# A change to a kernel

A Trainium2 kernel in Tile. Each change is traced through the code before it is run; then its result is given, and at the end why.

## The inputs

From the reference program:

~~~python
D_MODEL = 1024
BATCH = 1
SEQ = 256
DEPTH = 2
N_MIXERS = 2
N_POOL_LAYERS = (DEPTH + 1) // 2
N_DN_LAYERS = DEPTH // 2
RMS_EPS = 1e-6
POOL_WINDOWS = (2, 4, 8, 16)
POOL_GROUPS = len(POOL_WINDOWS)
POOL_GROUP_DIM = D_MODEL // POOL_GROUPS
DN_HEAD_DIM = 128
DN_HEADS = D_MODEL // DN_HEAD_DIM
DN_KEY_DIM = DN_HEADS * DN_HEAD_DIM
DN_CONV = 4
DN_CHUNK = 64
DN_IN_DIM = 4 * DN_KEY_DIM + 2 * DN_HEADS
DENSE_FF = 2816
N_EXPERTS = 8
TOP_K = 2
EXPERT_FF = 3584
DEPTH_2 = 1
MEM_LEN = 256
HD = 64
SB_HEADS = 8
FOX_HEADS = 8
MEM_HEADS = 4
MEM_HD = 128
D_SB = SB_HEADS * HD
D_FOX = FOX_HEADS * HD
D_MEM = MEM_HEADS * MEM_HD
N_BRANCH = 3
D_FF = 4 * D_MODEL
BLOCK_Q = 128
EPS = 1e-6
NEG_INF = -1e30
SPLITS = (D_SB, D_SB, D_SB, D_FOX, D_FOX, D_FOX, FOX_HEADS, D_MEM, N_BRANCH * D_MODEL)
D_IN = sum(SPLITS)
_drawn_inputs = setup_inputs
def setup_inputs(seed=0):
    out = dict(first_inputs(seed))
    for name, value in second_inputs(seed + 1).items():
        if name != "x":
            out[name + "_2"] = value
    return out
def setup_inputs(seed=0):
    import zlib
    import numpy as np
    out = dict(_drawn_inputs(seed))
    spreads = {}
    factors = {'g_mix_norm_2': 5.423,
     'g_mem_norm_2': 8.0,
     'g_fox_q_2': 8.0,
     'g_fox_k_2': 8.0,
     'g_mem_q_2': 8.0,
     'g_mem_k_2': 8.0,
     'g_mlp_norm_2': 9.36}
    for name, (base, spread) in spreads.items():
        noise = np.random.default_rng([zlib.crc32(name.encode()), seed]).standard_normal(out[name].shape)
        drawn = base * np.exp(spread * noise) if base else spread * noise
        out[name] = __import__('jax').numpy.asarray(drawn.astype(out[name].dtype))
    for name, factor in factors.items():
        out[name] = (out[name] * factor).astype(out[name].dtype)
    return out
~~~

## The kernel

This version passes the check below. Parts that the changes do not touch are left out, as marked.

~~~python
import math
from contextlib import ExitStack, contextmanager, nullcontext
import numpy as np
import concourse.bass as bass
import concourse.tile as tile
from concourse import mybir
from concourse._compat import with_exitstack
F32 = mybir.dt.float32
F32R = mybir.dt.float32r
BF16 = mybir.dt.bfloat16
I32 = mybir.dt.int32
AF = mybir.ActivationFunctionType
OP = mybir.AluOpType
AX = mybir.AxisListType
PSUM = bass.MemoryType.PSUM
D = 1024
NT = 256
KD = D // 128
FF0 = 2816
# ... lines 20 to 29 stand in the diff
NEG = -1.0e30
HD = 64
OFF_SBQ, OFF_SBK, OFF_SBV = 0, 512, 1024
OFF_FQ, OFF_FK, OFF_FV = 1536, 2048, 2560
OFF_FL, OFF_MQ, OFF_GT = 3072, 3080, 3592
def tblk(name, c0, k=KD, w=128):
    return (name, "t", c0, k, w)
def nrow(name, r0, c0, w, k=1):
    return (name, "n", r0, c0, w, k)
def ffn_units(pairs, up_units, down):
    out = []
    for i in range(pairs + 1):
        if i < pairs:
            out += up_units(i)
        if i:
            out += [nrow(down, 2 * (i - 1) + r, 0, D) for r in range(2)]
    return out
def plan_first():
    u = [nrow("pool_w_in", k, 0, D) for k in range(KD)]
    u += [("pool_w_group", "g", g) for g in range(4)]
    u += ffn_units(11, lambda i: [tblk("ffn_w_gate", (2 * i + r) * 128) for r in range(2)]
                   + [tblk("ffn_w_up", (2 * i + r) * 128) for r in range(2)], "ffn_w_down")
    u += [tblk("dn_w_in", 4096, KD, 16)]
    for c0 in (0, 512):
        u += [nrow("w_mem_kv_2", k, c0, 512, 2) for k in range(0, KD, 2)]
    for p in range(4):
        for part in range(2):
            u += [tblk("dn_w_in", part * 1024 + (2 * p + r) * 128) for r in range(2)]
    for p in range(4):
        for part in range(2, 4):
            u += [tblk("dn_w_in", part * 1024 + (2 * p + r) * 128) for r in range(2)]
# ... lines 61 to 77 stand in the diff
    def nat(c0):
        return [nrow(w, j, c0, 512, 2) for j in range(0, KD, 2)]
    def branch(i, name):
        r = []
        for b in range(0, 8, 2):
            r += [tblk(w, OFF_GT + i * 1024 + (b + j) * 128) for j in range(2)]
            r += [tblk(name, (b + j) * 128, 4) for j in range(2)]
        return r
    for b in range(4):
        u += [tblk(w, OFF_SBQ + b * 128), tblk(w, OFF_SBK + b * 128)]
    u += nat(OFF_SBV)
    for c0 in (OFF_FQ, OFF_FK, OFF_FV, OFF_MQ):
        u += nat(c0)
    u += branch(0, "w_branch_sb_2")
    u += branch(1, "w_branch_fox_2")
    u += branch(2, "w_branch_mem_2")
    u += [nrow("w_out_2", k, 0, D) for k in range(KD)]
    u += ffn_units(16, lambda i: [tblk("w_ff_up_2", (2 * i + r) * 128) for r in range(2)],
                   "w_ff_down_2")
    return u
def unit_cols(u):
    kind = u[1]
    if kind == "t":
        return u[3] * u[4]
    if kind == "n":
        return u[4] * u[5]
    if kind == "g":
        return 512
    return u[5]
def pack_tiles(units, cap, first=()):
    tiles, cur, n = [], [], 0
    for u in units:
        c = unit_cols(u)
        if n + c > (first[len(tiles)] if len(tiles) < len(first) else cap):
            tiles.append((cur, n))
            cur, n = [], 0
# ... lines 114 to 117 left out
def lay_unit(inp, u):
    w = inp[u[0]][0]
    kind = u[1]
    if kind == "t":
        _, _, c0, k, n = u
        return w[:k * 128, c0:c0 + n].reshape(k, 128, n).transpose(1, 0, 2).reshape(128, k * n)
    if kind == "n":
        _, _, r0, c0, n, k = u
# ... lines 126 to 128 left out
    _, _, e, r, c0, n = u
    return w[e, r * 128:(r + 1) * 128, c0:c0 + n]
def lay_stream(inp, units, cap, first=()):
    tiles = pack_tiles(units, cap, first)
# ... lines 133 to 143 left out
def const_cols():
# ... lines 145 to 151 left out
    parts["ones"] = np.ones((128, 128))
    parts["ones2"] = (p // 64 == f // 64)
    parts["negi"] = np.where(p <= f, 0.0, NEG)
    parts["negs"] = np.where(p < f, 0.0, NEG)
    parts["negc"] = np.where(p >= f, 0.0, NEG)
# ... lines 157 to 159 left out
    parts["m1t"] = ((f // 1) == (p // 1) + 1) & ((p // 2) == (f // 2))
    parts["lt8"] = np.broadcast_to((np.arange(8)[None, :] < np.arange(8)[:, None]).reshape(1, 64), (128, 64))
    icnt = np.zeros((128, 8))
    for g, w in enumerate((2, 4, 8, 16)):
        for t in range(2):
# ... lines 165 to 170 stand in the diff
    out = np.zeros((128, 4, 2, 256), np.float32)
    for g, w in enumerate((2, 4, 8, 16)):
        cnt = np.minimum(t + 1, w)
        for sc in range(2):
            d = t - (s + sc * 128)
            out[:, g, sc] = ((d >= 0) & (d < w)) * 1.0 - (d == 0) * cnt
    return out.reshape(128, 2048)
def small_cols(inp):
# ... lines 179 to 183 left out
    parts["fqg"] = np.concatenate([fq, fq]).reshape(128, 1)
    parts["fkg"] = np.concatenate([fk, fk]).reshape(128, 1)
# ... lines 186 to 188 left out
    for n, a in (("dtb", "dn_dt_bias"), ("alog", "dn_a_log"), ("rb", "moe_router_b"), ("bf", "b_forget_2")):
        parts[n] = np.broadcast_to(inp[a][0].reshape(1, 8), (128, 8))
# ... lines 191 to 193 left out
def lay_inputs(inputs):
    inp = {k: np.asarray(v) for k, v in inputs.items()}
    rows = np.stack([inp["norm_mix_g"][0], inp["norm_ffn_g"][0], inp["norm_mix_g"][1], inp["norm_ffn_g"][1],
                     inp["final_norm_g"], inp["pool_scale"][0], inp["g_mem_norm_2"][0],
                     inp["g_mix_norm_2"][0], inp["g_mlp_norm_2"][0]])
    sm = small_cols(inp)
    return {
        "x": np.ascontiguousarray(inp["x"][0]),
        "mem": np.ascontiguousarray(inp["mem_2"][0]),
        "rows": np.ascontiguousarray(rows),
# ... lines 204 to 209 stand in the diff
    }
CH = [(r, c) for r in range(2) for c in range(2)]
# ... lines 212 to 219 stand in the diff
        self.where = []
        for i, (us, n) in enumerate(self.tiles):
            c = 0
            for u in us:
                self.where.append((i, c))
                c += unit_cols(u)
        self.offs = [0]
        for _, n in self.tiles:
            self.offs.append(self.offs[-1] + n)
        self.loaded = {}
        self.next_load = 0
        self.i = 0
        self.spare = spare
    def load(self, pieces=1):
        i = self.next_load
        if i >= len(self.tiles):
            return
        n = self.tiles[i][1]
        r = self.raw.tile([128, self.cap], F32, name="raw")
        step = n // pieces
        for c in range(0, n, step):
            ap = bass.AP(tensor=self.src.tensor, offset=self.src.offset + self.offs[i] * 128 + c,
                         ap=[[n, 128], [1, step]])
# ... lines 243 to 260 stand in the diff
            eng.tensor_tensor(lo[:, :n], raw, hi[:, :n].bitcast(F32), op=OP.subtract)
        return hi, lo
class KB:
    def __init__(self, ctx, tc, I, out):
        self.ctx, self.tc, self.I, self.out = ctx, tc, I, out
        self.nc = tc.nc
        self.r, self.sts, self.sqs = {}, {}, {}
        self.pins = [None, None, 0]
    def pool(self, name, bufs=1, **kw):
        return self.tc.tile_pool(name=name, bufs=bufs, reuse_waits="tile", **kw)
    def setup(self, wsp):
        nc, I = self.nc, self.I
        enter, pool = self.ctx.enter_context, self.pool
        self.cp = enter(pool("consts"))
# ... lines 275 to 281 stand in the diff
            nc.sync.dma_start(self.h[:, c], x[:, c])
        self.g0 = self.row(0)
        cc = const_cols()
        n = sum(v.shape[1] for v in cc.values())
        ct = self.cp.tile([128, n], F32, name="cst")
        nc.sync.dma_start(ct[:, :128], I["cst"][:, :128])
        self.C = {}
        o = 0
        for k, v in cc.items():
            self.C[k] = ct[:, o:o + v.shape[1]]
            o += v.shape[1]
        m = sum(w for _, w in SMALL_COLS)
        st = self.cp.tile([128, m], F32, name="smallc")
        o = 0
# ... lines 296 to 304 stand in the diff
        self.rest = rest
    def start(self):
        self.st.load(self.st.tiles[0][1] // 1024)
        self.hsum(self.h, 0)
        self.hsum(self.h, 1)
    def row(self, i):
        g = self.gp.tile([128, D], F32, name="grow", bufs=2)
        r = self.I["rows"]
        self.nc.sync.dma_start(g, bass.AP(tensor=r.tensor, offset=r.offset + i * D, ap=[[0, 128], [1, D]]))
        return g
    def mm3(self, out, l, r, first, last):
        mm = self.nc.tensor.matmul
        mm(out, l[0], r[0], start=first, stop=False)
        mm(out, l[0], r[1], start=False, stop=False)
        mm(out, l[1], r[0], start=False, stop=last)
    def split_ps(self, hi, lo, ps):
        self.last_hi = self.nc.scalar.copy(hi, ps)
        self.last_lo = self.nc.vector.tensor_tensor(lo, ps, hi.bitcast(F32), op=OP.subtract)
    def hold(self, act, dve, units):
        self.pins = [act, dve, units]
    def first(self, ins, others):
# ... lines 326 to 340 left out
    def behind(self, last=None):
        hi, lo = last or (self.last_hi, self.last_lo)
        with self.tc.issue_after(hi.ins), self.tc.issue_after(lo.ins):
            yield
# ... lines 345 to 347 left out
        V = self.nc.vector
# ... lines 349 to 351 left out
        for _ in range(3):
# ... lines 353 to 357 left out
        V, pool = self.nc.vector, self.sp
# ... lines 359 to 363 left out
        for _ in range(3):
# ... lines 365 to 378 left out
        t = self.sp.tile([128, 1], F32, name="st")
        self.sts[c] = self.nc.vector.scalar_tensor_tensor(t, s[:, 0:1], EPS, s[:, 1:2], op0=OP.add, op1=OP.add)
        (self.r if r is None else r)[c] = self.rsqrt1(t, "r%d" % c)
    def norm_t(self, h, g, pool, ps, dst=None, name="xn", tname="xT", tag="pt", r=None, tpool=None, prio=1000,
               late=(), tight=False):
# ... lines 384 to 387 left out
        hi = (tpool or pool).tile([128, KD, NT], F32R, name=tname + "h")
        lo = (tpool or pool).tile([128, KD, NT], F32R, name=tname + "l")
# ... lines 390 to 399 left out
                        nc.tensor.transpose(p[:, j], xn[:, c, (4 * q + j) * 128:(4 * q + j + 1) * 128], self.C["ident"])
# ... lines 401 to 407 left out
    def lin_t(self, st, xT, out, name, k=KD):
# ... lines 409 to 419 left out
    def small_n(self, st, xT, name, n, pool, ps, tag="pt"):
# ... lines 421 to 430 left out
            nc.tensor.transpose(p[:, c], t[:, cs(c)], self.C["ident"][:n, :n])
        return p
    def lin_n(self, st, xT, acc, name, k=KD, group=4):
        for j in range(0, k, group):
            ws = [st.nxt(name) for _ in range(group)]
# ... lines 436 to 439 left out
    def add_acc(self, acc):
        self.late = []
        for c in range(2):
            with self.soon(1000):
                for n in range(2):
                    s = self.h[:, c, n * 512:(n + 1) * 512]
                    ins = self.nc.vector.tensor_tensor(s, acc[c][n], s, op=OP.add)
# ... lines 447 to 449 left out
    def pool_layer(self, st):
        nc, tc, I = self.nc, self.tc, self.I
        with self.pool("pl", 1) as pl, self.pool("plps", 4, space=PSUM) as ps, \
                self.pool("placc", 1, space=PSUM) as pa:
            xn, xT = self.norm_t(self.h, self.g0, pl, ps)
            acc = self.acc_tiles(pa)
# ... lines 456 to 470 left out
                p = ps.tile([128, 2, NT], F32, name="pt")
# ... lines 472 to 479 left out
            wg = [st.nxt("pool_w_group") for _ in range(4)]
            for c in range(2):
                for q in range(2):
                    p = ps.tile([128, 2, NT], F32, name="pt")
# ... lines 484 to 495 left out
                    hs = self.h[:, c, q * 512:(q + 1) * 512]
                    nc.vector.tensor_tensor(hs, y.rearrange("p a b -> p (a b)"), hs, op=OP.add)
                self.hsum(self.h, c)
    def ffn(self, st, row, pairs, up, down, gate=None, last=False, at=-1, extra=None):
        nc, tc = self.nc, self.tc
        with self.pool("ff", 1) as pl, self.pool("ffps", 4, space=PSUM) as ps, \
                self.pool("ffacc", 1, space=PSUM) as pa:
            sq = self.last_sq
            late = () if gate else self.late
            _, xT = self.norm_t(self.h, self.row(row), pl, ps, late=late, tight=not gate)
# ... lines 506 to 509 left out
                p = ps.tile([128, 2, NT], F32, name="pt")
# ... lines 511 to 519 left out
                    t = pl.tile([128, 2, NT], F32, name="hid", bufs=2)
# ... lines 521 to 558 left out
        nc, C = self.nc, self.C
        mm = nc.tensor.matmul
        V = nc.vector
# ... lines 562 to 567 left out
        nc.scalar.activation(e, e, AF.Exp, scale=-1.0)
        V.tensor_scalar(e, e, 1.0, None, op0=OP.add)
# ... lines 570 to 586 left out
        V.tensor_tensor(ekd, p, gc, op=OP.subtract)
        nc.scalar.activation(ekd, ekd, AF.Exp)
        return beta, gd, gc, ngc, egc, ekd
    def dn_core(self, st, xT, dec, pl, wk, pa, pm):
        nc, C = self.nc, self.C
        mm = nc.tensor.matmul
        V = nc.vector
        beta, gd, gc, ngc, egc, ekd = dec
        def proj(part, hp):
            ps = pa.tile([128, 2, NT], F32, name="pt")
# ... lines 597 to 610 left out
        def normed(part, hp, y):
            p = pm.tile([128, 4, 128], F32, name="pn", bufs=2)
            for i, (r, c) in enumerate(CH):
                nc.tensor.transpose(p[:, i], y[:, r, cs(c)], C["ident"])
# ... lines 615 to 620 left out
            rs = self.rsqrt(s, wk, 4, "l2r")
# ... lines 622 to 625 left out
                nc.tensor.transpose(p[:, r, cs(c)], n[:, i], C["ident"])
# ... lines 627 to 664 left out
        acc = [[pm.tile([128, 512], F32, name="pn", bufs=2) for n in range(2)],
               [pm.tile([128, 512], F32, name="pm%d" % n) for n in range(2)]]
        for hp in range(4):
            o, z = outs[hp]
            p = pa.tile([128, 4, 128], F32, name="pt")
            for i in range(4):
                nc.tensor.transpose(p[:, i], o[:, i], C["ident"])
# ... lines 672 to 674 left out
            ws = [st.nxt("dn_w_out") for _ in range(2)]
# ... lines 676 to 679 left out
        nc, V = self.nc, self.nc.vector
# ... lines 681 to 684 left out
        nc.scalar.activation(e, e, AF.Exp, scale=-1.0)
        V.tensor_scalar(u, e, 1.0, None, op0=OP.add)
        V.tensor_scalar(d, u, -1.0, None, op0=OP.add)
        V.tensor_tensor(d, e, d, op=OP.subtract)
        nc.scalar.activation(e, u, AF.Ln)
        V.reciprocal(u, u)
        V.tensor_tensor(d, d, u, op=OP.mult)
        V.tensor_tensor(e, e, d, op=OP.add)
        V.scalar_tensor_tensor(out, x, 0.0, e, op0=OP.max, op1=OP.add)
    def dn_solve(self, hp, qT, kT, wk, pm, beta, dt):
        nc, C = self.nc, self.C
        mm, V = nc.tensor.matmul, nc.vector
# ... lines 697 to 711 left out
        V.tensor_tensor(QK, p, dt, op=OP.mult)
# ... lines 713 to 715 left out
        V.tensor_tensor(W, b4(C["ident"]), W, op=OP.subtract)
# ... lines 717 to 723 left out
                nc.tensor.transpose(p[:, i], W[:, i], C["ident"])
# ... lines 725 to 738 left out
    def dn_out(self, hp, prep, vT, wk, pm, beta, egc):
        nc, C = self.nc, self.C
        mm, V = nc.tensor.matmul, nc.vector
# ... lines 742 to 746 left out
            nc.tensor.transpose(p[:, i], vT[:, r, cs(c)], C["ident"])
# ... lines 748 to 789 left out
        V.tensor_scalar(s, s, 1.0 / 128, EPS, op0=OP.mult, op1=OP.add)
        rs = self.rsqrt(s, wk, 4, "l2r")
        V.tensor_tensor(o, o, rs[:, :, None].to_broadcast([128, 4, 128]), op=OP.mult)
        return o
    def route(self, pl, rp, ps):
        nc, tc, C, V = self.nc, self.tc, self.C, self.nc.vector
        st = self.st
        mm = nc.tensor.matmul
        g = self.row(3)
        trisb = rp.tile([128, 128], BF16, name="trisb")
        onesb = rp.tile([128, 128], BF16, name="onesb")
        nc.gpsimd.tensor_copy(trisb, C["tris"])
        nc.gpsimd.tensor_copy(onesb, C["ones"])
# ... lines 803 to 808 stand in the diff
                sl = slice(q * 512, (q + 1) * 512)
                ins = V.tensor_tensor(hg[:, c, sl], self.h[:, c, sl], g[:, sl], op=OP.mult)
                if c == 0 and q == 1:
                    self.first(ins, self.late + [self.sts[0]])
                p = ps.tile([128, 4, 128], F32, name="pt")
                for j in range(4):
                    nc.tensor.transpose(p[:, j], hg[:, c, (4 * q + j) * 128:(4 * q + j + 1) * 128], C["ident"])
                copied = nc.scalar.copy(hT[:, 4 * q:4 * q + 4, cs(c)], p)
            if c == 0:
                self.first(copied, [self.sqs[1, 0], self.sqs[1, 1]])
# ... lines 819 to 822 left out
            p = ps.tile([128, NE], F32, name="pt")
# ... lines 824 to 832 left out
        V.tensor_tensor(gt, lb, l1, op=OP.is_gt)
        V.tensor_tensor(eq, lb, l1, op=OP.is_equal)
        V.tensor_tensor(eq, eq, C["lt8"].rearrange("p (a b) -> p a b", a=NE)[:, None].to_broadcast([128, 2, NE, NE]),
                        op=OP.mult)
        V.tensor_tensor(gt, gt, eq, op=OP.add)
        V.tensor_reduce(rank, gt, axis=AX.X, op=OP.add)
        self.sel = pl.tile([128, 2, NE], F32, name="sel")
        selb = rp.tile([128, 2, NE], BF16, name="selb")
        V.tensor_scalar(selb, rank, 2.0, None, op0=OP.is_lt)
        p = ps.tile([128, 3, NE], F32, name="pt")
# ... lines 843 to 847 left out
        self.pos = pl.tile([128, 3, NE], F32, name="pos")
        V.tensor_copy(self.pos, p)
        V.tensor_scalar(self.sel, rank, 2.0, None, op0=OP.is_lt)
        m = rp.tile([128, 2], F32, name="mx")
        V.tensor_reduce(m, lg, axis=AX.X, op=OP.max)
        V.tensor_tensor(lg, lg, m[:, :, None].to_broadcast([128, 2, NE]), op=OP.subtract)
        nc.scalar.activation(lg, lg, AF.Exp)
        self.gates = pl.tile([128, 2, NE], F32, name="gates")
        self.weigh = lg, pl.tile([128, 2], F32, name="sg")
    def gate(self):
        V = self.nc.vector
        lg, m = self.weigh
        V.tensor_tensor(lg, lg, self.sel, op=OP.mult)
        V.tensor_reduce(m, lg, axis=AX.X, op=OP.add)
# ... lines 862 to 871 left out
        _, self.mT = self.norm_t(mem, self.row(6), rp, ps, dst=mem, tname="mT", r=r)
        self.rp = rp
    def memory(self, st, pa, pm):
        nc, C = self.nc, self.C
        acc = [pm.tile([128, 512], F32, name="pn", bufs=2) for _ in range(2)]
        self.heads(self.nat512(st, self.mT, "w_mem_kv_2", acc), 4, C["mkg"], self.mk, self.rp, pa)
        acc = [pm.tile([128, 512], F32, name="pm%d" % i) for i in range(2)]
        for c, p in enumerate(self.nat512(st, self.mT, "w_mem_kv_2", acc)):
            nc.scalar.copy(self.mv[:, c], p)
    def gather(self, e, wk, pt):
        nc, C, V = self.nc, self.C, self.nc.vector
        mm = nc.tensor.matmul
        oh = wk.tile([128, 2, 128], F32, name="oh")
        for c in range(2):
            ins = V.tensor_scalar(oh[:, c], C["iota"], self.pos[:, c, e:e + 1], self.sel[:, c, e:e + 1],
                                  op0=OP.is_equal, op1=OP.mult)
# ... lines 888 to 988 stand in the diff
        with self.pool("b2", 1) as pl, ExitStack() as first:
            px = first.enter_context(self.pool("b2x", 1))
            with self.pool("b2ps", 3, space=PSUM) as pa, self.pool("b2pm", 1, space=PSUM) as pm:
                xT, finish = self.entry(px, pl, pa)
                lf, nF = self.forget(st, xT, pl, pm)
                q, k, v = self.qkv(pl)
                for b in range(4):
                    p = self.pair_t(st, xT, "w_in_2", pa)
                    nc.scalar.activation(q[:, b], p[:, 0], AF.Copy, scale=0.125)
                    nc.scalar.copy(k[:, b], p[:, 1])
# ... lines 999 to 1001 left out
                first.close()
# ... lines 1003 to 1007 left out
    def nat(self, st, xT, pa, t):
        acc = [pa.tile([128, 512], F32, name="pt") for _ in range(2)]
# ... lines 1010 to 1012 left out
    def entry(self, px, pl, ps):
        nc, V = self.nc, self.nc.vector
# ... lines 1015 to 1019 left out
        def scale(eng, c, q):
# ... lines 1021 to 1030 left out
        t1, t2 = [[self.sp.tile([128, 1], F32, name=n) for _ in range(2)] for n in ("st", "st2")]
# ... lines 1032 to 1037 left out
        _, xT = self.norm_t(hg, self.gm, px, ps, r=r2, tpool=pl, prio=0, tight=True)
        self.hold(sq, self.last_xn, 5)
        last = self.last_hi, self.last_lo
# ... lines 1041 to 1047 left out
    def pair_t(self, st, xT, name, pa, k=KD):
        p = pa.tile([128, 2, NT], F32, name="pt")
# ... lines 1050 to 1062 left out
    def heads(self, ps2, n, gain, out, wk, ps, tag="pt", bufs=None):
        nc, V = self.nc, self.nc.vector
# ... lines 1065 to 1076 left out
                nc.tensor.transpose(p[:, j], sq[:, j * 128:(j + 1) * 128], self.C["ident"])
            nc.scalar.activation(out[:, :, cs(c)], p, AF.Copy, scale=gain)
    def forget(self, st, xT, pl, pm):
        nc, C, V = self.nc, self.C, self.nc.vector
        mm = nc.tensor.matmul
# ... lines 1082 to 1094 left out
    def mix(self, st, xT, first, lf, nF, pl, wk, pa, pm):
        nc, C, V = self.nc, self.C, self.nc.vector
# ... lines 1097 to 1101 left out
        raw = pl.tile([128, 2, 2, 512], F32, name="fqk", tag="merged")
# ... lines 1103 to 1128 left out
        self.heads(nat(pl.tile([128, 2, 512], F32, name="mqn", tag="v2", bufs=2)), 4, C["mqg"], mq, wk, pm, tag="pr", bufs=2)
# ... lines 1130 to 1136 left out
        acc = [[pm.tile([128, 512], F32, name="pz", bufs=2) for n in range(2)],
               [pm.tile([128, 512], F32, name="pr", bufs=2) for n in range(2)]]
        for g in range(2):
# ... lines 1140 to 1142 left out
            ws = [st.nxt("w_out_2") for _ in range(4)]
# ... lines 1144 to 1148 left out
        nc, C, V = self.nc, self.C, self.nc.vector
        mm = nc.tensor.matmul
# ... lines 1151 to 1178 left out
    def fox(self, hb, q, k, v, lf, nF, o, wk, pm):
        nc, C, V = self.nc, self.C, self.nc.vector
        mm = nc.tensor.matmul
        po = pm.tile([128, NT], F32, name="po")
        for r in range(2):
# ... lines 1184 to 1211 left out
                nc.tensor.transpose(pT[:, j * 128:(j + 1) * 128], z[:, j * 128:(j + 1) * 128], C["ident"])
            pt = wk.tile([128, 384], F32, name="fxp", tag="s2")
# ... lines 1214 to 1217 left out
    def mematt(self, hh, mq, mk, mv, o, wk, pm):
        nc, C, V = self.nc, self.C, self.nc.vector
        mm = nc.tensor.matmul
# ... lines 1221 to 1226 left out
        V.tensor_reduce(m, pz, axis=AX.X, op=OP.max)
        V.tensor_scalar(m, m, -sc, None, op0=OP.mult)
        z = wk.tile([128, 2, NT], F32, name="mmz", tag="z2")
        for c in range(2):
            nc.scalar.activation(z[:, c], pz[:, c], AF.Exp, bias=m[:, c:c + 1], scale=sc, accum_out=l[:, c:c + 1])
# ... lines 1232 to 1235 left out
        for c in range(2):
            for s in range(2):
                nc.tensor.transpose(pT[:, s, c * 128:(c + 1) * 128], z[:, c, s * 128:(s + 1) * 128], C["ident"])
        pt = wk.tile([128, 2, NT], F32, name="mmp", tag="s2")
        nc.scalar.copy(pt, pT)
        po = pm.tile([128, NT], F32, name="po")
        for s in range(2):
            mm(po, mv[:, s, hh * 128:(hh + 1) * 128], pt[:, s], start=s == 0, stop=s == 1)
# ... lines 1244 to 1250 stand in the diff
            self.overflow(pg, pt, pd)
    def overflow(self, pg, pt, pd):
        nc, C, V = self.nc, self.C, self.nc.vector
        mm = nc.tensor.matmul
        sm = self.stm
        index = {u: i for i, u in enumerate(sm.units)}
# ... lines 1257 to 1267 stand in the diff
        V.tensor_scalar(pos, self.pos[:, 0:2], -128.0, None, op0=OP.add)
        for e in range(NE):
            for c in range(2):
                V.tensor_scalar(oh[:, c], C["iota"], pos[:, c, e:e + 1], self.sel[:, c, e:e + 1],
                                op0=OP.is_equal, op1=OP.mult)
            for q in range(2):
                p = pt.tile([128, 512], F32, name="pt")
                for j in range(4):
                    for c in range(2):
                        mm(p[:, j * 128:(j + 1) * 128], self.hn[:, c, (4 * q + j) * 128:(4 * q + j + 1) * 128],
                           oh[:, c], start=c == 0, stop=c == 1)
                nc.scalar.copy(xg[:, q * 512:(q + 1) * 512], p)
            p = pt.tile([128, 260], F32, name="pt")
            for c in range(2):
                nc.tensor.transpose(p[:, c * 128:(c + 1) * 128], oh[:, c], C["ident"])
# ... lines 1283 to 1314 stand in the diff
                for t in range(2):
                    p = pt.tile([128, 512], F32, name="pt")
                    mm(p, oht[:, t * 128:(t + 1) * 128], ys, start=True, stop=True)
                    hs = self.h[:, t, s * 512:(s + 1) * 512]
                    V.tensor_tensor(hs, p, hs, op=OP.add)
@with_exitstack
def build(ctx, tc, I, out):
    kb = KB(ctx, tc, I, out)
    kb.setup(5)
    raws = ExitStack()
    kb.st.raw = raws.enter_context(kb.pool("rawa", 3, side="right"))
    kb.start()
    kb.pool_layer(kb.st)
    with kb.pool("mkv") as mkp:
        kb.mk = mkp.tile([128, 4, NT], F32, name="mk")
        kb.mv = mkp.tile([128, 2, 512], F32, name="mv")
        kb.mems = ExitStack()
        rp = kb.mems.enter_context(kb.pool("mem", side="right"))
        kb.ffn(kb.st, 1, 11, "ffn_w_up", "ffn_w_down", gate="ffn_w_gate", at=6,
               extra=lambda ps: kb.mem_norm(rp, ps))
        kb.deltanet(kb.st)
        with kb.pool("moe") as pl:
            with kb.pool("rt") as rp, kb.pool("rtps", 4, space=PSUM) as ps:
# ... lines 1338 to 1345 stand in the diff
    raws.close()
_OUT = (1, NT, D)
def kernel(**inputs):
    import concourse.bacc as _bacc
    from concourse.bass_utils import run_bass_kernel_spmd as _run
# ... lines 1351 to 1355 left out
    out = nc.dram_tensor("out_0_dram", (NT, D), F32, kind="ExternalOutput").ap()
# ... lines 1357 to 1360 left out
~~~

## The check

Each version is built for the chip and then run in the instruction-level simulator with its race detector on. The run must end, and the outputs must be finite and agree with the reference within bounds. A version can fail by a data race, a semaphore race, a deadlock, NaN or inf, wrong values, a read of memory that it has not written, or a refusal by the build. The simulator fills memory that was never written with NaN and refuses most reads of bytes that still belong to an earlier tile. Tile gives a tile its slot at its first write; tiles of one tag take their slots in the order in which the code first writes them, while other ready work may be reordered; a deadlock over slots is found when the kernel is built.

## Change 1, to the kernel above

~~~diff
--- before.py
+++ after.py
@@ -20,10 +20,11 @@
 FF1 = 4096
 NE = 8
 FE = 3584
-FC = 896
+FFC = (1024, 1024, 1024, 512)
 RAW_D = 3072
-RAW_M = 4608
-FIRST_M = (1792, 1792)
+RAW_M = 4096
+RAWS_M = 7
+FIRST_M = (2048, 2048)
 SPARE_2 = list(range(2, 6)) + list(range(85, 91))
 LN_EXP = "natural_log_exp_and_others"
 EPS = 1e-6
@@ -61,17 +62,16 @@
     u += [nrow("dn_w_out", k, 0, D) for k in range(KD)]
     return u
 def plan_moe():
-    u = []
-    n = NE * 4
-    for i in range(n + 1):
-        if i < n:
-            e, c = divmod(i, 4)
-            for w in ("moe_w_gate", "moe_w_up"):
-                u += [(w, "e", e, k, c * FC, FC) for k in range(KD)]
-        if i:
-            e, c = divmod(i - 1, 4)
-            u += [("moe_w_down", "e", e, c * 7 + k, 0, D) for k in range(7)]
-    return u
+    u, last = [], []
+    for e in range(NE):
+        f0 = 0
+        for w in FFC:
+            for name in ("moe_w_gate", "moe_w_up"):
+                u += [(name, "e", e, k, f0, w) for k in range(KD)]
+            u += last
+            last = [("moe_w_down", "e", e, (f0 + f) // 128, 0, D) for f in range(0, w, 128)]
+            f0 += w
+    return u + last
 def plan_second():
     w = "w_in_2"
     u = [tblk(w, OFF_FL, KD, 8)]
@@ -165,6 +165,10 @@
             icnt[:, t * 4 + g] = 1.0 / np.minimum(np.arange(t * 128, t * 128 + 128) + 1, w)
     parts["icnt"] = icnt
     return {k: np.ascontiguousarray(v, dtype=np.float32) for k, v in parts.items()}
+def slot_const():
+    f = np.broadcast_to(np.arange(128), (128, 128))
+    quad = np.arange(128)[:, None] // 32 == np.arange(4)
+    return np.concatenate([f % 64, 64 + f % 32, 96 + f % 32, quad], axis=1).astype(np.float32)
 def band_const():
     s = np.arange(128)[:, None]
     t = np.arange(256)[None, :]
@@ -204,6 +208,7 @@
         "small": np.ascontiguousarray(np.concatenate([sm[n] for n, _ in SMALL_COLS], axis=1)),
         "cst": np.concatenate([v for v in const_cols().values()], axis=1),
         "band": band_const(),
+        "slots": slot_const(),
         "w_first": lay_stream(inp, plan_first(), RAW_D),
         "w_moe": lay_stream(inp, plan_moe(), RAW_M, FIRST_M),
         "w_second": lay_stream(inp, plan_second(), RAW_D),
@@ -212,8 +217,8 @@
 def cs(c):
     return slice(c * 128, (c + 1) * 128)
 class Stream:
-    def __init__(self, kb, units, src, cap, wsp, first=(), spare=()):
-        self.kb, self.src, self.cap, self.wsp = kb, src, cap, wsp
+    def __init__(self, kb, units, src, cap, first=(), spare=()):
+        self.kb, self.src, self.cap = kb, src, cap
         self.raw = None
         self.tiles = pack_tiles(units, cap, first)
         self.units = units
@@ -243,18 +248,20 @@
             self.kb.nc.sync.dma_start(r[:, c:c + step], ap)
         self.loaded[i] = r
         self.next_load += 1
-    def nxt(self, expect=None):
-        nc = self.kb.nc
+    def plain(self, expect=None):
         u = self.units[self.i]
         assert expect is None or u[0] == expect, (u, expect)
         t, c = self.where[self.i]
         self.i += 1
         while self.next_load <= t:
             self.load()
-        n = unit_cols(u)
-        raw = self.loaded[t][:, c:c + n]
-        hi = self.wsp.tile([128, 1024], F32R, name="whi")
-        lo = self.wsp.tile([128, 1024], F32R, name="wlo")
+        return self.loaded[t][:, c:c + unit_cols(u)]
+    def nxt(self, expect=None):
+        nc = self.kb.nc
+        n = unit_cols(self.units[self.i])
+        raw = self.plain(expect)
+        hi = self.kb.wsp.tile([128, 1024], F32R, name="whi")
+        lo = self.kb.wsp.tile([128, 1024], F32R, name="wlo")
         eng = nc.gpsimd if self.i in self.spare else nc.vector
         with self.kb.held():
             nc.scalar.copy(hi[:, :n], raw)
@@ -275,7 +282,8 @@
         self.hp = enter(pool("hres"))
         self.gp = enter(pool("gp"))
         self.sp = enter(pool("small", 2))
-        self.wsp = enter(pool("wsp", wsp, side="right"))
+        self.wsps = ExitStack()
+        self.wsp = self.wsps.enter_context(pool("wsp", wsp, side="right"))
         self.h = self.hp.tile([128, 2, D], F32, name="h")
         x = I["x"].rearrange("(c p) d -> p c d", p=128)
         for c in range(2):
@@ -296,9 +304,9 @@
         for k, w in SMALL_COLS:
             self.C[k] = st[:, o:o + w]
             o += w
-        self.st = Stream(self, plan_first(), I["w_first"], RAW_D, self.wsp)
-        self.stm = Stream(self, plan_moe(), I["w_moe"], RAW_M, self.wsp, FIRST_M, spare=range(1, 6))
-        self.st2 = Stream(self, plan_second(), I["w_second"], RAW_D, self.wsp, spare=SPARE_2)
+        self.st = Stream(self, plan_first(), I["w_first"], RAW_D)
+        self.stm = Stream(self, plan_moe(), I["w_moe"], RAW_M, FIRST_M)
+        self.st2 = Stream(self, plan_second(), I["w_second"], RAW_D, spare=SPARE_2)
         def rest():
             nc.sync.dma_start(ct[:, 128:], I["cst"][:, 128:])
             nc.sync.dma_start(st, I["small"])
@@ -803,6 +811,9 @@
         hT = rp.tile([128, KD, NT], F32, name="hgT")
         hg = rp.tile([128, 2, D], F32, name="hg")
         self.hn = pl.tile([128, 2, D], F32, name="hn")
+        slots = pl.tile([128, 388], F32, name="slots")
+        nc.sync.dma_start(slots, self.I["slots"])
+        C["iotas"], C["quad"] = slots[:, :384], slots[:, 384:]
         lg = pl.tile([128, 2, NE], F32, name="lg")
         for c in range(2):
             for q in range(2):
@@ -888,101 +899,172 @@
         if e == 0:
             with self.tc.issue_after(ins.ins):
                 self.gate()
-        xg = (wk.tile([128, KD, 128], F32R, name="xgh"), wk.tile([128, KD, 128], F32R, name="xgl"))
+        xg = wk.tile([128, KD, 128], F32, name="xg")
         for q in range(2):
             p = pt.tile([128, 4, 128], F32, name="pt")
             for j in range(4):
                 for c in range(2):
                     mm(p[:, j], self.hn[:, c, (4 * q + j) * 128:(4 * q + j + 1) * 128], oh[:, c],
                        start=c == 0, stop=c == 1)
-            self.split_ps(xg[0][:, 4 * q:4 * q + 4], xg[1][:, 4 * q:4 * q + 4], p)
-        p = pt.tile([128, 260], F32, name="pt")
-        for c in range(2):
-            nc.tensor.transpose(p[:, c * 128:(c + 1) * 128], oh[:, c], C["ident"])
-        for c in range(2):
-            mm(p[:, 256:257], oh[:, c], self.gates[:, c, e:e + 1], start=c == 0, stop=c == 1)
-        oht = wk.tile([128, 2, 128], F32R, name="oht")
-        nc.scalar.copy(oht, p[:, :256].rearrange("p (c t) -> p c t", c=2))
-        gs = wk.tile([128, 1], F32, name="gslot")
-        nc.scalar.copy(gs, p[:, 256:257])
-        return xg, oht, gs
+            nc.scalar.copy(xg[:, 4 * q:4 * q + 4], p)
+        return xg
+    def spread(self, e, wk, pt):
+        nc, C, V = self.nc, self.C, self.nc.vector
+        og = wk.tile([128, 2, 384], F32, name="og", bufs=1)
+        for c in range(2):
+            V.tensor_scalar(og[:, c], C["iotas"], self.pos[:, c, e:e + 1], self.gates[:, c, e:e + 1],
+                            op0=OP.is_equal, op1=OP.mult)
+        p = pt.tile([128, 2, 128], F32, name="pt")
+        for t in range(2):
+            nc.tensor.transpose(p[:, t], og[:, t, 0:128], C["ident"])
+        first = wk.tile([128, 2, 128], F32, name="og1")
+        nc.scalar.copy(first, p)
+        p = pt.tile([128, 2, 2, 128], F32, name="pt")
+        for r in range(2):
+            for t in range(2):
+                nc.tensor.transpose(p[:, r, t], og[:, t, (r + 1) * 128:(r + 2) * 128], C["ident"])
+        more = wk.tile([128, 4, 2, 2, 128], F32, name="og2", bufs=1)
+        for n in range(4):
+            nc.scalar.activation(more[:, n], p, AF.Copy, scale=C["quad"][:, n:n + 1])
+        return first, more
     def experts(self, raws):
-        with self.pool("mogu", 4, space=PSUM) as pg, self.pool("most", 2, space=PSUM) as pt, \
-                self.pool("mody", 2, space=PSUM) as pd:
+        with self.pool("mogu", 1, space=PSUM) as pg, self.pool("most", 2, space=PSUM) as pt, \
+                self.pool("mody", 1, space=PSUM) as pd:
             with self.pool("mow", 2) as wk:
                 self.expert_loop(wk, pg, pt, pd)
             raws.close()
+    def arms(self, rounds):
+        for n in self.tc.Switch({mybir.EngineType.PE: rounds}, 3):
+            yield range(n)
     def expert_loop(self, wk, pg, pt, pd):
         nc, C, V = self.nc, self.C, self.nc.vector
+        mm = nc.tensor.matmul
         st = self.stm
-        lists = {0: self.gather(0, wk, pt)}
+        self.pins[2] = 0
+        lists, spreads = {0: self.gather(0, wk, pt)}, {}
         cnt = wk.tile([128, 1], F32, name="cntf", bufs=1)
         self.cnti = wk.tile([128, 1], I32, name="cnti", bufs=1)
-        with self.behind():
-            V.tensor_reduce(cnt, self.pos[:, 2], axis=AX.X, op=OP.max)
-            V.tensor_copy(self.cnti, cnt)
-        accs = {}
+        more = wk.tile([128, NE], F32, name="more", bufs=1)
+        rnd = wk.tile([128, NE], I32, name="rounds", bufs=1)
+        V.tensor_scalar(more, self.pos[:, 2], 64.0, None, op0=OP.is_gt)
+        V.scalar_tensor_tensor(more, self.pos[:, 2], 96.0, more, op0=OP.is_gt, op1=OP.add)
+        V.tensor_copy(rnd, more)
+        V.tensor_reduce(cnt, self.pos[:, 2], axis=AX.X, op=OP.max)
+        V.tensor_copy(self.cnti, cnt)
+        gx, ux = [pg.tile([128, 2, 256], F32, name=n) for n in ("gx", "ux")]
+        dx = self.dx = pd.tile([128, 2, 256], F32, name="dx")
+        for t in (gx, ux, dx):
+            V.memset(t, 0.0)
+        chunks = [(e, c) for e in range(NE) for c in range(len(FFC))]
+        acc = {}
+        rounds = {}
         prev = None
-        n = NE * 4
-        def half(xg, k, w, p):
-            for s in range(2):
-                self.mm3(p[s][:, :448], (xg[0][:, k], xg[1][:, k]),
-                         (w[0][:, s * 448:(s + 1) * 448], w[1][:, s * 448:(s + 1) * 448]), k == 0, k == KD - 1)
-        for i in range(n + 1):
+        def main(p, xg, ws, w):
+            for k in range(KD):
+                for s in range(2):
+                    mm(p[s * 64:(s + 1) * 64, :w], xg[:, k, 0:64], ws[k][:, s * w:(s + 1) * w],
+                       start=k == 0, stop=k == KD - 1)
+        def extra(p, r, xg, ws, w):
+            for k in range(KD):
+                for q in range(4):
+                    mm(p[q * 32:(q + 1) * 32, r, :w], xg[:, k, 64 + 32 * r:96 + 32 * r], ws[k][:, q * w:(q + 1) * w],
+                       start=k == 0, stop=k == KD - 1, skip_group_check=True)
+        def extra_t(p, r, hidx, w):
+            for j in range(w // 128):
+                nc.tensor.transpose(p[:, r, j], hidx[:, r, j * 128:(j + 1) * 128], C["ident"])
+        def extra_down(r, hTx, ws, c):
+            n = len(ws) // 4
+            for f, w in enumerate(ws):
+                g, j = divmod(f, n)
+                for q in range(4):
+                    mm(dx[q * 32:(q + 1) * 32, r], hTx[:, r, j, g * 32:(g + 1) * 32], w[:, q * 256:(q + 1) * 256],
+                       start=r == 0 and c == 0 and f == 0, stop=c == len(FFC) - 1 and f == len(ws) - 1,
+                       skip_group_check=True)
+        for i in range(len(chunks) + 1):
             cur = None
-            if i < n:
-                e, c = divmod(i, 4)
-                xg = lists[e][0]
-                hid = wk.tile([128, FC], F32, name="hid")
-                for part, name in enumerate(("moe_w_gate", "moe_w_up")):
-                    p = [pg.tile([128, 512], F32, name="gu") for _ in range(2)]
-                    for k in range(KD):
-                        half(xg, k, st.nxt(name), p)
-                    for s in range(2):
-                        hs = hid[:, s * 448:(s + 1) * 448]
-                        if part == 0:
-                            nc.scalar.activation(hs, p[s][:, :448], AF.Silu)
-                        else:
-                            V.tensor_tensor(hs, p[s][:, :448], hs, op=OP.mult)
-                hT = (wk.tile([128, 7, 128], F32R, name="hTh"), wk.tile([128, 7, 128], F32R, name="hTl"))
-                for j0, j1 in ((0, 4), (4, 7)):
-                    p = pt.tile([128, 4, 128], F32, name="pt")
-                    for j in range(j0, j1):
-                        nc.tensor.transpose(p[:, j - j0], hid[:, j * 128:(j + 1) * 128], C["ident"])
-                    self.split_ps(hT[0][:, j0:j1], hT[1][:, j0:j1], p[:, :j1 - j0])
-                cur = (e, c, hT)
-                if c == 1 and e + 1 < NE:
+            if i < len(chunks):
+                e, c = chunks[i]
+                w = FFC[c]
+                if c == 0:
+                    rounds[e] = nc.values_load(rnd[0:1, e:e + 1], engines=(mybir.EngineType.PE,), min_val=0, max_val=2)
+                xg = lists[e]
+                wg = [st.plain("moe_w_gate") for _ in range(KD)]
+                p = pg.tile([128, 512], F32, name="pg")
+                main(p, xg, wg, w // 2)
+                hid = wk.tile([128, 512], F32, name="hid")
+                nc.scalar.activation(hid[:, :w // 2], p[:, :w // 2], AF.Silu)
+                wu = [st.plain("moe_w_up") for _ in range(KD)]
+                p = pg.tile([128, 512], F32, name="pu")
+                main(p, xg, wu, w // 2)
+                V.tensor_tensor(hid[:, :w // 2], p[:, :w // 2], hid[:, :w // 2], op=OP.mult)
+                for rs in self.arms(rounds[e]):
+                    for r in rs:
+                        extra(gx, r, xg, wg, w // 4)
+                        extra(ux, r, xg, wu, w // 4)
+                hidx = wk.tile([128, 2, 256], F32, name="hidx")
+                nc.scalar.activation(hidx[:, :, :w // 4], gx[:, :, :w // 4], AF.Silu)
+                V.tensor_tensor(hidx[:, :, :w // 4], ux[:, :, :w // 4], hidx[:, :, :w // 4], op=OP.mult)
+                if c == 1:
+                    spreads[e] = self.spread(e, wk, pt)
+                if c == 2 and e + 1 < NE:
                     lists[e + 1] = self.gather(e + 1, wk, pt)
             if prev:
-                e, c, hT = prev
-                if c == 0:
-                    accs[e] = [pd.tile([128, 512], F32, name="dacc") for _ in range(2)]
-                k = 0
-                while k < 7:
-                    m = 4 if e == NE - 1 and c == 3 and k == 3 else 1
-                    ws = [st.nxt("moe_w_down") for _ in range(m)]
-                    for s in range(2):
-                        for j, w in enumerate(ws):
-                            self.mm3(accs[e][s], (hT[0][:, k + j], hT[1][:, k + j]),
-                                     (w[0][:, s * 512:(s + 1) * 512], w[1][:, s * 512:(s + 1) * 512]),
-                                     c == 0 and k == 0, c == 3 and k + j == 6)
-                    k += m
-                if c == 3:
-                    _, oht, gs = lists.pop(e)
-                    acc = accs.pop(e)
-                    for s in range(2):
-                        yh = wk.tile([128, 512], F32R, name="yh")
-                        yl = wk.tile([128, 512], F32R, name="yl")
-                        nc.scalar.activation(yh, acc[s], AF.Copy, scale=gs)
-                        V.scalar_tensor_tensor(yl, acc[s], gs, yh.bitcast(F32), op0=OP.mult, op1=OP.subtract)
-                        for t in range(2):
-                            p = pt.tile([128, 512], F32, name="pt")
-                            nc.tensor.matmul(p, oht[:, t], yh, start=True, stop=False)
-                            nc.tensor.matmul(p, oht[:, t], yl, start=False, stop=True)
-                            hs = self.h[:, t, s * 512:(s + 1) * 512]
-                            self.late = [V.tensor_tensor(hs, p, hs, op=OP.add)]
-                    if e == 4:
-                        self.rare(pg, pt, pd)
+                e0, c0, hT, hTx = prev
+                if c0 == 0:
+                    acc[e0] = pd.tile([128, 512], F32, name="dacc")
+                wd = [st.plain("moe_w_down") for _ in range(FFC[c0] // 128)]
+                for f, wf in enumerate(wd):
+                    s, j = divmod(f, len(wd) // 2)
+                    for n in range(2):
+                        mm(acc[e0][n * 64:(n + 1) * 64], hT[:, j, s * 64:(s + 1) * 64], wf[:, n * 512:(n + 1) * 512],
+                           start=c0 == 0 and f == 0, stop=c0 == len(FFC) - 1 and f == len(wd) - 1)
+            if i < len(chunks):
+                p = pt.tile([128, 4, 128], F32, name="pt")
+                for j in range(w // 256):
+                    nc.tensor.transpose(p[:, j], hid[:, j * 128:(j + 1) * 128], C["ident"])
+                cur_hT = wk.tile([128, 4, 128], F32, name="hT")
+                nc.scalar.copy(cur_hT[:, :w // 256], p[:, :w // 256])
+                px = pt.tile([128, 2, 2, 128], F32, name="pt")
+                cur_hTx = wk.tile([128, 2, 2, 128], F32, name="hTx")
+                if i < 2:
+                    V.memset(px, 0.0)
+            if prev and i < len(chunks) and e0 == e:
+                for rs in self.arms(rounds[e]):
+                    for r in rs:
+                        extra_t(px, r, hidx, w // 4)
+                        extra_down(r, hTx, wd, c0)
+            else:
+                if prev:
+                    for rs in self.arms(rounds[e0]):
+                        for r in rs:
+                            extra_down(r, hTx, wd, c0)
+                if i < len(chunks):
+                    for rs in self.arms(rounds[e]):
+                        for r in rs:
+                            extra_t(px, r, hidx, w // 4)
+            if i < len(chunks):
+                V.tensor_copy(cur_hTx[:, :, :w // 512], px[:, :, :w // 512])
+                cur = (e, c, cur_hT, cur_hTx)
+            if prev and c0 == len(FFC) - 1:
+                first, more2 = spreads.pop(e0)
+                y = wk.tile([128, 512], F32, name="y", bufs=1)
+                nc.scalar.copy(y, acc.pop(e0))
+                yx = wk.tile([128, 2, 256], F32, name="yx", bufs=1)
+                V.tensor_copy(yx, dx)
+                for t in range(2):
+                    ps = [pt.tile([128, 512], F32, name="pt") for _ in range(2)]
+                    for n in range(2):
+                        mm(ps[n], first[n * 64:(n + 1) * 64, t], y[n * 64:(n + 1) * 64], start=True, stop=True)
+                    for rs in self.arms(rounds[e0]):
+                        for r in rs:
+                            for n in range(4):
+                                mm(ps[n // 2][:, (n % 2) * 256:(n % 2 + 1) * 256], more2[:, n, r, t], yx[:, r],
+                                   start=False, stop=True, skip_group_check=True)
+                    for n in range(2):
+                        hs = self.h[:, t, n * 512:(n + 1) * 512]
+                        self.late = [V.tensor_tensor(hs, ps[n], hs, op=OP.add)]
+                if e0 == 4:
+                    self.rare(pg, pt, pd)
             prev = cur
     def block2(self, st):
         nc, V = self.nc, self.nc.vector
@@ -1244,7 +1326,7 @@
         self.put_o(o, hh, po, wk)
     def rare(self, pg, pt, pd):
         t = self.stm.where[self.stm.i][0]
-        while self.stm.next_load < min(t + 4, len(self.stm.tiles)):
+        while self.stm.next_load < min(t + RAWS_M - 2, len(self.stm.tiles)):
             self.stm.load()
         most = self.nc.values_load(self.cnti[0:1, 0:1], min_val=0, max_val=NT)
         with self.tc.If(most > 128):
@@ -1257,11 +1339,14 @@
         def unit(u):
             t, c = sm.where[index[u]]
             n, w = sm.tiles[t][1], unit_cols(u)
-            r = self.wsp.tile([128, 1024], F32, name="whi")
+            r = rs[sum(used) % 3]
+            used.append(1)
             nc.sync.dma_start(r[:, :w], bass.AP(tensor=sm.src.tensor, offset=sm.src.offset + sm.offs[t] * 128 + c,
                                                 ap=[[n, 128], [1, w]]))
             return r
-        misc, xg, hid, hT, y = [self.wsp.tile([128, 1024], F32, name="wlo") for _ in range(5)]
+        room = [sm.raw.tile([128, RAW_M], F32, name="raw") for _ in range(2)]
+        misc, xg, hid, hT, y, *rs = [t[:, i:i + 1024] for t in room for i in range(0, RAW_M, 1024)]
+        used = []
         pos = misc[:, 0:2 * NE].rearrange("p (c e) -> p c e", c=2)
         oh = misc[:, 128:384].rearrange("p (c t) -> p c t", c=2)
         oht = misc[:, 512:769]
@@ -1283,32 +1368,35 @@
             for c in range(2):
                 mm(p[:, 256:257], oh[:, c], self.gates[:, c, e:e + 1], start=c == 0, stop=c == 1)
             nc.scalar.copy(oht, p[:, :257])
-            acc = [pd.tile([128, 512], F32, name="dacc") for _ in range(2)]
-            for c in range(4):
+            acc = [pd.tile([128, 512], F32, name="dacc"), self.dx.rearrange("p r d -> p (r d)")]
+            f0 = 0
+            for fw in FFC:
+                halves = range(fw // 512)
                 for part, name in enumerate(("moe_w_gate", "moe_w_up")):
-                    p = [pg.tile([128, 512], F32, name="gu") for _ in range(2)]
+                    p = [pg.tile([128, 512], F32, name=n) for n in ("pg", "pu")]
                     for k in range(KD):
-                        w = unit((name, "e", e, k, c * FC, FC))
-                        for s in range(2):
-                            mm(p[s][:, :448], xg[:, k * 128:(k + 1) * 128], w[:, s * 448:(s + 1) * 448],
+                        w = unit((name, "e", e, k, f0, fw))
+                        for s in halves:
+                            mm(p[s], xg[:, k * 128:(k + 1) * 128], w[:, s * 512:(s + 1) * 512],
                                start=k == 0, stop=k == KD - 1)
-                    for s in range(2):
-                        hs = hid[:, s * 448:(s + 1) * 448]
+                    for s in halves:
+                        hs = hid[:, s * 512:(s + 1) * 512]
                         if part == 0:
-                            nc.scalar.activation(hs, p[s][:, :448], AF.Silu)
+                            nc.scalar.activation(hs, p[s], AF.Silu)
                         else:
-                            V.tensor_tensor(hs, p[s][:, :448], hs, op=OP.mult)
-                for j0, j1 in ((0, 4), (4, 7)):
+                            V.tensor_tensor(hs, p[s], hs, op=OP.mult)
+                for s in halves:
                     p = pt.tile([128, 512], F32, name="pt")
-                    for j in range(j0, j1):
-                        nc.tensor.transpose(p[:, (j - j0) * 128:(j - j0 + 1) * 128], hid[:, j * 128:(j + 1) * 128],
+                    for j in range(4):
+                        nc.tensor.transpose(p[:, j * 128:(j + 1) * 128], hid[:, (4 * s + j) * 128:(4 * s + j + 1) * 128],
                                             C["ident"])
-                    nc.scalar.copy(hT[:, j0 * 128:j1 * 128], p[:, :(j1 - j0) * 128])
-                for k in range(7):
-                    w = unit(("moe_w_down", "e", e, c * 7 + k, 0, D))
+                    nc.scalar.copy(hT[:, s * 512:(s + 1) * 512], p)
+                for k in range(fw // 128):
+                    w = unit(("moe_w_down", "e", e, f0 // 128 + k, 0, D))
                     for s in range(2):
                         mm(acc[s], hT[:, k * 128:(k + 1) * 128], w[:, s * 512:(s + 1) * 512],
-                           start=c == 0 and k == 0, stop=c == 3 and k == 6)
+                           start=f0 == 0 and k == 0, stop=f0 + fw == FE and k == fw // 128 - 1)
+                f0 += fw
             for s in range(2):
                 ys = y[:, s * 512:(s + 1) * 512]
                 nc.scalar.activation(ys, acc[s], AF.Copy, scale=oht[:, 256:257])
@@ -1338,8 +1426,10 @@
                 kb.route(pl, rp, ps)
             kb.gf, kb.gm = kb.row(4), kb.row(7)
             raws.close()
-            kb.stm.raw = raws.enter_context(kb.pool("rawm", 4, side="right"))
+            kb.wsps.close()
+            kb.stm.raw = raws.enter_context(kb.pool("rawm", RAWS_M, side="right"))
             kb.experts(raws)
+        kb.wsp = kb.ctx.enter_context(kb.pool("wspb", 5, side="right"))
         kb.st2.raw = raws.enter_context(kb.pool("rawb", 3, side="right"))
         kb.block2(kb.st2)
     kb.ffn(kb.st2, 8, 16, "w_ff_up_2", "w_ff_down_2", last=True)
~~~

### Trace

1. The hunks, in order.
- Constants: chunks `FFC` of 1024, 1024, 1024, 512; raw tiles of 4096 fp32, 7 bufs.
- `plan_moe`: gate, up, then the previous chunk's down units.
- `slot_const` and input `slots`, [128, 388].
- `Stream`: new `plain` returns raw fp32 views; `nxt` takes `kb.wsp`.
- `setup`, `route`: `wsp` becomes closable; `slots` is loaded into `C["iotas"]`, `C["quad"]`.
- `gather`, `spread`, `arms`, `expert_loop`: PSUM tags `gx`, `ux`, `pg`, `pu`, `pt`, `dx`, `dacc`; PE-only `Switch` arms.
- `rare`, `overflow`: scratch cut from two `raw` tiles; `dx` reused as an accumulator.
- `build`: `wsp` closed, `rawm` 7 bufs, new pool `wspb`.

2. Stream order and slots. The code consumes 8 gate, 8 up, then `wd` of the previous chunk, which matches the plan. A full chunk packs four units per tile: gate 2, up 2, down 2 tiles. Gate and up stay live until the `extra` arm, and `wd` until the later arm. At i=0, `FIRST_M` gives two tiles of 2 units, then 4 gate, then two up tiles: five live. The peak of six fits seven slots. The 512 chunk puts 8 gate units in one tile, 8 up in one, and its 4 down units in one.

3. `rare` at e0=4 runs in trip i=20, after the gate and up of (5,0) and the down of (4,3). It preloads t..t+4, five tiles, and `room` takes the two left: 5+2=7. Eight 1024-wide views give five names plus three `rs`. The count closes exactly.

4. PSUM space. `gx`, `ux`, `pg`, `pu` are 2 KiB each, 4 banks; `pt` 2 banks; `dx` and `dacc` 2 banks. The total is 8 of 8. SBUF: `rawm` grows from 4×18=72 to 7×16=112 KiB, and closing `wsp` frees 5×2×4=40 KiB. In `mow`, `xg` drops 8 KiB, `hT` drops 10, `hid` drops 3, `yh`/`yl` (8) go; `og` 3, `og2` 8, `hidx` 4, `hTx` 4, `y` and `yx` 4 arrive. The net change is near zero.

5. Operands. `main` writes 64 partitions at 0 and 64; `extra` writes quadrants `q*32`. The flags in `extra`: round 0 finishes all k before round 1's `start` clears the bank, and the clear leaves the data. In the down matmul, `hT[:, j, s*64:...]` has K=128, and f = s·n+j matches the hidden column `s*w/2 + j*128`. For w=512, `extra` has width 128, one transpose, `n=1`, g=f: consistent.

6. `extra_down` flags. `start=r == 0 and c == 0 and f == 0` clears each quadrant of the `dx` bank once per expert. The Trainium skill, "PSUM — Partial Sum Buffer", states that a start clears bits over the whole bank on the written quadrants, and that a later group on disjoint columns then overwrites at its first matmul. Round 1 uses columns 256–511 and so starts fresh. `yx` copies `dx` in trip i=4, before the next expert's first down in trip 5.

7. Scatter. `mm(ps[n], first[n*64:...], y[n*64:...])` uses row tiles 0 and 64, each in its own PSUM tile, so no bank is shared across row tiles at that point. The extra matmuls, with `start=False`, then add with K=128 onto set bits. They use a different tiling from the 64-row writes before them, and the skill's collision warning covers row tiles of one mode; this remains a lesser suspicion. `iotas` = f%64, 64+f%32, 96+f%32 match slots 0–63, 64–95, 96–127; `quad` keeps quadrant n for column block n. `gates` is multiplied by `sel` in `gate`, whose tail is left out.

8. Who writes `gx`, `ux`, `dx` when rounds is 0? `V.memset(t, 0.0)` writes each once, and each is a single tile for the whole loop. Their unconditional reads are therefore of their own bytes. Closed.

9. Who writes `px`? It is a fresh tile of tag `pt` (2 bufs) in each trip: `px = pt.tile([128, 2, 2, 128], F32, name="pt")`. Its writers are `V.memset(px, 0.0)` under `if i < 2`, and `extra_t(px, r, ...)` for `r in range(n)`. Its reader is unconditional and covers both rounds: `V.tensor_copy(cur_hTx[:, :, :w // 512], px[:, :, :w // 512])`.
- Trips 0 and 1: memset, so every byte belongs to `px`.
- Trip 2 (e=0, c=2): no memset. The slot has meanwhile been shared with the `p` of the `hid` transposes, the two `spread` tiles of trip 1 and the two `gather` tiles of trip 2, all tag `pt`.
- Arm 0 writes nothing, arm 1 writes only `px[:, 0]`, arm 2 writes both.

10. Which arm runs? 256 tokens × 2 choices = 512 assignments over 8 experts, a mean of 64. `more` is 2 only where `pos[:, 2]` exceeds 96. All eight experts above 96 would need at least 776 assignments, more than 512. At most five experts reach arm 2, so at least three run with n ≤ 1. For such an expert, in any trip with i ≥ 2, `px[:, 1]` is never written under that tile, and the vector copy reads bytes left by an earlier `pt` tile. The memsets of trips 0 and 1 only initialise the banks under other tiles' names. The stale values would be harmless to the result, since `extra_down` reads `hTx[:, r]` only for rounds that ran, but the simulator refuses most reads of bytes belonging to an earlier tile, and likely this one. The read occurs at trip 2 if expert 0 holds 96 tokens or fewer, otherwise at the first such expert.

11. Remaining places. The arms hold only PE instructions while their consumers sit on ACT and DVE; how the waits are balanced over empty arms lies in `Switch`, which is not printed, and the Trainium skill does not say. `rnd` is written by `V.tensor_copy` before the first `values_load`. The removed `behind()` and `pins[2] = 0` drop ordering hints only. In `overflow`, skipped unless a count exceeds 128, `pu` for the 512 chunk is allocated and never used; `acc[1]` reuses `dx` after `yx` has copied it and before expert 5's first down. `wspb` opens after `rawm` and `moe` close, ahead of `rawb`.

12. Weighing. Space, slot counts, indices and accumulation flags close on the printed lines. The read of `px[:, 1]` without a writer is met on every schedule, by the count in step 10, and ranks first. Below it stand a possible bank conflict at the scatter, which comes only at trip 4, and a possible build refusal around `Switch` or the unused `pu`, which the printed lines do not establish. The forecast is a refused read of bytes still belonging to an earlier `pt` tile at the `cur_hTx` copy.

Verdict before the run: it reads memory that it has not written, or goes out of bounds (chance of passing: 17 in 100).

### Result

The version read memory that it had not written, or went out of bounds.

~~~text
RuntimeError: Attempt to read data for psum tensor pt_6235 (id: 241) accessed memory that's potentially conflicting with
  - pt_6198 (line 904, id: 239)
~~~

## Trying a fix

Steps 9 and 10 found it: `pt_6235` (id 241) is the unwritten `px`, and `pt_6198` (line 904, id 239) is a `gather` tile `p`, likely that of q=1 in trip 2. The zeroing must cover every trip, since `px[:, 1]` has only a conditional writer.

~~~diff
--- before.py
+++ after.py
@@ -1027,6 +1027,5 @@
                 px = pt.tile([128, 2, 2, 128], F32, name="pt")
                 cur_hTx = wk.tile([128, 2, 2, 128], F32, name="hTx")
-                if i < 2:
-                    V.memset(px, 0.0)
+                V.memset(px, 0.0)
             if prev and i < len(chunks) and e0 == e:
                 for rs in self.arms(rounds[e]):
~~~

Each `px` now has an unconditional first write covering everything that `cur_hTx` reads, whichever arm runs. Trips 0 and 1 already used the same memset, and no tile or byte is added. The order of slots for `pt` stays that of the code. `gx`, `ux` and `dx` are already zeroed once each. The remaining risk is a fault hidden behind this stop, in the scatter of trip 4 or in `rare`. Chance of passing: 77 in 100.

The patched version passed the check.

The pass confirms that zeroing `px` each trip clears the refused read; the patched version was not run on a chip. It removes the read that the check refuses and keeps the whole change, at the price of a Vector write in 30 more trips, ahead of the transposes. By the printed code the bytes that only the memset wrote are never used in a result, so the patch quiets the check and leaves the computed values as they were. "`px[:, 1]` has only a conditional writer" holds from trip 2 on, and for `px[:, 0]` too. The q=1, trip 2 owner is inferred. Shrinking the memset to `:w // 512` would also do.

## Why change 1 failed

The rule is the check's own: most reads of bytes belonging to an earlier tile are refused, this vector copy's among them, and a tile owns only what is written under it. Before the change, each transposed `p` was written unconditionally and `split_ps` read just `p[:, :j1 - j0]`, the part written.

Only the checker objects: `extra_down` reads `hTx[:, r]` just for rounds whose transposes ran, so stale bytes reach no result (on a chip, not run).

The trace in hindsight. Steps 9 and 10 decided it: a fresh `px` each trip, the memset limited to `i < 2`, an unconditional two-round copy, and 8×97=776 > 512.

Step 7 (the tail of `gate`) and step 11 (`Switch`) rested on lines left out. The failing version already reached the simulator, which settles that the build accepts `Switch` and the unused `pu`. The patched version keeps the scatter matmuls of step 7 unchanged and passes, so the check finds no conflict there; on a chip that suspicion stays open. The message names no trip or expert, but an earlier owner from `gather` fits a trip with `c == 2`, such as trip 2.

To carry over. When a change puts a tile's writer inside a runtime arm and leaves its reader outside, check that every byte read is written under that same tile whichever arm runs, either before the arms or within each of them. A memset in the first trips covers only those trips' tiles, not later tiles that reuse the slot.
